# A change to a kernel

A Trainium2 kernel in Tile for eight cores. Each change is traced through the code before it is run; then its result is given, and at the end why.

## The reference

~~~python
import math
import jax, jax.numpy as jnp
from jax import lax
import numpy as np
D_MODEL = 1024
BATCH = 1
SEQ = 512
DEPTH = 2
N_META = 16
N_A = DEPTH // 2
N_B = DEPTH - N_A
N_HEADS = 8
HEAD_DIM = D_MODEL // N_HEADS
D_FF = 2816
CONV_WIDTH = 3
BLOCK = 128
PAD = (-N_META) % BLOCK
LN_EPS = 1e-5
DEEPNORM_ALPHA = (2 * DEPTH) ** 0.25
DEEPNORM_BETA = (8 * DEPTH) ** -0.25
NEG_INF = -1e30
kernel_name = "yoco_shortconv_fox_macaron_deepnorm"
def layer_norm(x, g, b):
    xf = x.astype(jnp.float32)
    mu = jnp.mean(xf, axis=-1, keepdims=True)
    var = jnp.mean(jnp.square(xf - mu), axis=-1, keepdims=True)
    y = (xf - mu) * lax.rsqrt(var + LN_EPS) * g.astype(jnp.float32) + b.astype(jnp.float32)
    return y.astype(x.dtype)
def swiglu(x, wg, wu, wd):
    return (jax.nn.silu(x @ wg) * (x @ wu)) @ wd
def short_conv(x, w_in, w_conv, w_out):
    bgate, cgate, val = jnp.split(x @ w_in, 3, axis=-1)
    u = cgate * val
    y = lax.conv_general_dilated(
        u, w_conv[:, None, :].astype(u.dtype),
        window_strides=(1,), padding=[(CONV_WIDTH - 1, 0)],
        dimension_numbers=("NWC", "WIO", "NWC"),
        feature_group_count=D_MODEL)
    return (bgate * y) @ w_out
def shared_kv(h, kv_w, f_bias):
    bsz, L, _ = h.shape
    kvf = h @ kv_w
    k = kvf[..., :D_MODEL].reshape(bsz, L, N_HEADS, HEAD_DIM)
    v = kvf[..., D_MODEL:2 * D_MODEL].reshape(bsz, L, N_HEADS, HEAD_DIM)
    f_logit = (kvf[..., 2 * D_MODEL:] + f_bias).astype(jnp.float32)
    log_f = jax.nn.log_sigmoid(f_logit)
    pad4 = ((0, 0), (PAD, 0), (0, 0), (0, 0))
    k = jnp.pad(k, pad4).transpose(0, 2, 1, 3)
    v = jnp.pad(v, pad4).transpose(0, 2, 1, 3)
    log_f = jnp.pad(log_f, ((0, 0), (PAD, 0), (0, 0)))
    c = jnp.cumsum(log_f, axis=1).transpose(0, 2, 1)
    return k, v, c
def forgetting_attention(h, w_q, w_o, k, v, c):
    bsz, L, _ = h.shape
    Lp = L + PAD
    n_blocks = Lp // BLOCK
    scale = 1.0 / math.sqrt(HEAD_DIM)
    q = (h @ w_q).reshape(bsz, L, N_HEADS, HEAD_DIM)
    q = jnp.pad(q, ((0, 0), (PAD, 0), (0, 0), (0, 0))).transpose(0, 2, 1, 3)
    k_pos = jnp.arange(Lp)
    def one_block(i):
        start = i * BLOCK
        qb = lax.dynamic_slice_in_dim(q, start, BLOCK, axis=2)
        cq = lax.dynamic_slice_in_dim(c, start, BLOCK, axis=2)
        s = jnp.einsum("bhqd,bhkd->bhqk", qb, k).astype(jnp.float32) * scale
        s = s + cq[..., :, None] - c[..., None, :]
        q_pos = start + jnp.arange(BLOCK)
        mask = (k_pos[None, :] <= q_pos[:, None]) & (k_pos[None, :] >= PAD)
        s = jnp.where(mask, s, NEG_INF)
        p = jax.nn.softmax(s, axis=-1)
        return jnp.einsum("bhqk,bhkd->bhqd", p.astype(v.dtype), v)
    o = lax.map(one_block, jnp.arange(n_blocks))
    o = o.transpose(1, 0, 3, 2, 4).reshape(bsz, Lp, D_MODEL)[:, PAD:]
    return o @ w_o
def setup_float32(seed: int = 0) -> dict:
    key = jax.random.key(0)
    ks = jax.random.split(key, 20)
    f32 = jnp.float32
    def nrm(k, shape, scale):
        return jax.random.normal(k, shape, f32) * scale
    d_s = D_MODEL ** -0.5
    f_s = D_FF ** -0.5
    x = nrm(ks[0], (BATCH, SEQ, D_MODEL), 1.0)
    meta = nrm(ks[1], (N_META, D_MODEL), 1.0)
    ffn1_wg = nrm(ks[2], (DEPTH, D_MODEL, D_FF), d_s)
    ffn1_wu = nrm(ks[3], (DEPTH, D_MODEL, D_FF), d_s)
    ffn1_wd = nrm(ks[4], (DEPTH, D_FF, D_MODEL), f_s * DEEPNORM_BETA)
    ffn2_wg = nrm(ks[5], (DEPTH, D_MODEL, D_FF), d_s)
    ffn2_wu = nrm(ks[6], (DEPTH, D_MODEL, D_FF), d_s)
    ffn2_wd = nrm(ks[7], (DEPTH, D_FF, D_MODEL), f_s * DEEPNORM_BETA)
    ln_gain = 1.0 + nrm(ks[8], (DEPTH, 3, D_MODEL), 0.02)
    ln_bias = nrm(ks[9], (DEPTH, 3, D_MODEL), 0.02)
    conv_w_in = nrm(ks[10], (N_A, D_MODEL, 3 * D_MODEL), d_s)
    conv_w = nrm(ks[11], (N_A, CONV_WIDTH, D_MODEL), CONV_WIDTH ** -0.5)
    conv_w_out = nrm(ks[12], (N_A, D_MODEL, D_MODEL), d_s * DEEPNORM_BETA)
    w_k = nrm(ks[13], (D_MODEL, D_MODEL), d_s)
    w_v = nrm(ks[14], (D_MODEL, D_MODEL), d_s * DEEPNORM_BETA)
    w_f = nrm(ks[15], (D_MODEL, N_HEADS), d_s * 0.5)
    kv_w = jnp.concatenate([w_k, w_v, w_f], axis=1)
    f_bias = 3.0 + nrm(ks[16], (N_HEADS,), 0.5)
    attn_w_q = nrm(ks[17], (N_B, D_MODEL, D_MODEL), d_s)
    attn_w_o = nrm(ks[18], (N_B, D_MODEL, D_MODEL), d_s * DEEPNORM_BETA)
    return {"x": x, "meta": meta,
            "ffn1_wg": ffn1_wg, "ffn1_wu": ffn1_wu, "ffn1_wd": ffn1_wd,
            "ffn2_wg": ffn2_wg, "ffn2_wu": ffn2_wu, "ffn2_wd": ffn2_wd,
            "ln_gain": ln_gain, "ln_bias": ln_bias,
            "conv_w_in": conv_w_in, "conv_w": conv_w, "conv_w_out": conv_w_out,
            "kv_w": kv_w, "f_bias": f_bias,
            "attn_w_q": attn_w_q, "attn_w_o": attn_w_o}
def reference_float32(x, meta, ffn1_wg, ffn1_wu, ffn1_wd, ffn2_wg, ffn2_wu, ffn2_wd,
              ln_gain, ln_bias, conv_w_in, conv_w, conv_w_out, kv_w, f_bias,
              attn_w_q, attn_w_o):
    bsz = x.shape[0]
    h = jnp.concatenate(
        [jnp.broadcast_to(meta.astype(x.dtype)[None], (bsz, N_META, D_MODEL)), x], axis=1)
    k_sh = v_sh = c_sh = None
    for l in range(DEPTH):
        h = layer_norm(DEEPNORM_ALPHA * h + 0.5 * swiglu(h, ffn1_wg[l], ffn1_wu[l], ffn1_wd[l]),
                       ln_gain[l, 0], ln_bias[l, 0])
        if l < N_A:
            mix = short_conv(h, conv_w_in[l], conv_w[l], conv_w_out[l])
        else:
            j = l - N_A
            mix = forgetting_attention(h, attn_w_q[j], attn_w_o[j], k_sh, v_sh, c_sh)
        h = layer_norm(DEEPNORM_ALPHA * h + mix, ln_gain[l, 1], ln_bias[l, 1])
        h = layer_norm(DEEPNORM_ALPHA * h + 0.5 * swiglu(h, ffn2_wg[l], ffn2_wu[l], ffn2_wd[l]),
                       ln_gain[l, 2], ln_bias[l, 2])
        if l == N_A - 1:
            k_sh, v_sh, c_sh = shared_kv(h, kv_w, f_bias)
    return h[:, N_META:]
_drawn_inputs = setup_float32
def setup_float32(seed=0):
    import zlib
    import numpy as np
    out = dict(_drawn_inputs(seed))
    spreads = {}
    factors = {'meta': 10.935, 'f_bias': 26.624, 'attn_w_q': 2.986}
    for name, (base, spread) in spreads.items():
        noise = np.random.default_rng([zlib.crc32(name.encode()), seed]).standard_normal(out[name].shape)
        drawn = base * np.exp(spread * noise) if base else spread * noise
        out[name] = __import__('jax').numpy.asarray(drawn.astype(out[name].dtype))
    for name, factor in factors.items():
        out[name] = (out[name] * factor).astype(out[name].dtype)
    return out
def setup_inputs():
    return {k: jnp.asarray(v).astype(jnp.bfloat16) for k, v in setup_float32(0).items()}
def reference(**inputs):
    out = reference_float32(**{k: v.astype(jnp.float32) for k, v in inputs.items()})
    return jax.tree.map(lambda v: v.astype(jnp.bfloat16), out)
~~~

## The kernel

This version passes the check below. Parts that the changes do not touch are left out, as marked.

~~~python
from concourse import mybir
import concourse.bass as bass
from concourse.masks import make_identity, make_causal_mask
CORES = ("core_a", "core_b", "hbm")
def input_shard_spec():
    return {
        "ffn1_wg": (None, None, CORES),
        "ffn1_wu": (None, None, CORES),
        "ffn1_wd": (None, CORES, None),
        "ffn2_wg": (None, None, CORES),
        "ffn2_wu": (None, None, CORES),
        "ffn2_wd": (None, CORES, None),
        "conv_w": (None, None, CORES),
        "conv_w_out": (None, CORES, None),
        "attn_w_q": (None, None, CORES),
        "attn_w_o": (None, CORES, None),
        "f_bias": (CORES,),
    }
GROUPS = [list(range(8))]
ALPHA = 4.0 ** 0.25
EPS = 1e-5
FT = ((0, 128), (128, 128), (256, 96))
SEED = -1.8343391965361263e-20
C3, CA, CB, CC = -0.31380043, 2.525840348338506, -1.675495131029699, 2.764005295886142
DG = ((0, 3), (3, 6), (6, 8))
NCH = 4
T0 = (0, 144, 272, 400)
NS = (144, 128, 128, 128)
NT0 = (18, 16, 16, 16, 8)
LAST = ((0, 0, 16), (1, 0, 16), (2, 0, 16), (3, 0, 8), (3, 8, 8))
KT = [(0, 16), (16, 144), (144, 272), (272, 400), (400, 528)]
BANKS = {"mm": 4, "ln": 1, "tr": 2, "wm": 1}
LOAD_START = 15.0
LOAD_DUTY = 0.42
WARM = 0.8
LNMM = False
NSEMS = 12
KSPLIT = (0,)
def PS(li, c):
    return PAIRS[li][c]
PAIRS = {
    0: (3, 3, 1, 3, 2),
    1: (3, 3, 0, 3, 0),
    2: (3, 2, 3, 3, 2),
    3: (2, 1, 2, 1, 0),
    4: (0, 1, 3, 3, 2),
    5: (3, 3, 0, 0, 0),
}
def SW(li, c):
    return SWAP[li][c]
SWAP = {
    0: (0, 1, 0, 0, 1),
    1: (0, 1, 1, 1, 1),
    2: (0, 1, 1, 1, 1),
    3: (0, 1, 0, 1, 1),
    4: (1, 1, 1, 0, 0),
    5: (1, 1, 1, 0, 0),
}
def DSPLIT(li, c):
    return EARLY[li][c]
EARLY = {
    0: (0, 1, 1, 1, 0),
    1: (0, 0, 0, 0, 0),
    2: (0, 0, 1, 0, 0),
    3: (1, 1, 0, 0, 1),
    4: (0, 0, 0, 0, 0),
    5: (1, 0, 0, 1, 1),
}
def HALF(li, c):
    return HALVES[li][c]
HALVES = {
    0: (0, 0, 0, 0, 0),
    1: (0, 0, 1, 1, 1),
    2: (1, 0, 1, 0, 0),
    3: (1, 0, 0, 0, 0),
    4: (0, 0, 0, 0, 1),
    5: (1, 1, 0, 0, 0),
}
def RS(li, c):
    return False
def PR(li, c):
    return -ORDER[li][c]
ORDER = {
    0: (-6.4, -6.3, 5.5, 5.6, 8.0),
    1: (23.3, 32.5, 48.1, 26.4, 38.2),
    2: (-3.9, 2.8, -2.0, 3.0, 15.9),
    2.6: (13.8, 8.9, 6.1, 21.0, 26.8),
    3: (8.7, 16.5, 19.3, 25.2, 9.7),
    4: (31.2, 39.6, 21.0, 40.4, 45.7),
    5: (48.7, 56.7, 61.4, 78.2, 80.4),
    6: (-17.4, -5.9, -27.9, -30.4, -12.5),
    7: (-2.4, 3.4, -9.7, -30.4, -35.5),
    8: (-12.7, -12.4, -6.6, -40.2, -28.0),
    9: (17.6, 9.0, -22.5, -15.1, 5.8),
    10: (55.1, 0.7, 35.9, 6.8, 38.2),
    11: (-14.2, -12.2, 9.6, -9.2, 19.0),
}
class Plan:
    COLL = (0.55, 0.35)
    def __init__(self):
        self.ops = []
        self.last_w = {}
        self.readers = {}
        self.cur = 0
    def bank(self, kind):
        return {"kind": kind, "ops": [], "tile": None}
    def op(self, eng, dur, fn, r=(), w=(), b=(), prio=None, table=None, release=0.0, kind=None):
        i = len(self.ops)
        deps = set()
        for k in r:
            deps |= self.last_w.get(k, set())
            self.readers.setdefault(k, set()).add(i)
        for k in w:
            deps |= self.last_w.get(k, set()) | self.readers.get(k, set())
            self.last_w[k] = {i}
            self.readers[k] = set()
        deps.discard(i)
        for x in b:
            x["ops"].append(i)
        engs = (eng,) if isinstance(eng, str) else eng
        self.ops.append(dict(i=i, engs=engs, dur=dur, fn=fn, deps=deps, b=b, prio=self.cur if prio is None else prio, table=table, release=release, kind=kind, w=list(w)))
        return i
    @staticmethod
    def lat(a, e, b):
        if b["kind"] == "out":
            return 1.0
        if a["kind"] == "coll":
            return Plan.COLL[1]
        if a["kind"] == "rs":
            return 2.9
        if a["kind"] == "load":
            return 1.0
        if b["kind"] == "rs":
            return 0.25
        pre = Plan.COLL[0] if b["kind"] == "coll" else 0.15
        if e == "PE":
            return 0.0 if "PE" in b["engs"] else 0.2
        return pre
    def schedule(self):
        ops = self.ops
        n = len(ops)
        succ = [[] for _ in range(n)]
        for o in ops:
# ... lines 144 to 146 left out
        for o in reversed(ops):
            i = o["i"]
            tail[i] = (max(o["dur"].values()) if isinstance(o["dur"], dict) else o["dur"]) + max([Plan.lat(o, o["engs"][0], ops[s]) + tail[s] for s in succ[i]], default=0.0)
        pending = [len(o["deps"]) for o in ops]
        ready = [o["release"] for o in ops]
        free = {"PE": 0.0, "DVE": 0.0, "ACT": 0.0, "POOL": 0.0, "DMA": 0.0, "NET": 0.0}
        table = "silu"
        slots = {k: [0.0] * c for k, c in BANKS.items()}
# ... lines 155 to 159 left out
        def alloc_at(o):
            t = 0.0
            for x in o["b"]:
                if "slot" not in x:
                    f = [s for s in slots[x["kind"]] if s is not None]
                    if not f:
                        return None
                    t = max(t, min(f))
            return t
        done = 0
        while done < n:
# ... lines 171 to 181 left out
            t0 = min(t for t, _, _ in opts)
            best = min((x for x in opts if x[0] <= t0 + 1e-9), key=lambda x: (-ops[x[2]]["prio"], -tail[x[2]], x[2]))
            t, e, i = best
            o = ops[i]
# ... lines 186 to 190 left out
            for x in o["b"]:
                if "slot" not in x:
                    s = min((s for s in range(len(slots[x["kind"]])) if slots[x["kind"]][s] is not None), key=lambda s: slots[x["kind"]][s])
                    x["slot"] = s
                    slots[x["kind"]][s] = None
# ... lines 196 to 213 left out
def kernel(tc, ins, outs):
# ... lines 215 to 218 left out
    A = mybir.ActivationFunctionType
    Op = mybir.AluOpType
    X = mybir.AxisListType.X
    V = nc.vector
    S = nc.scalar
    G = nc.gpsimd
# ... lines 225 to 227 left out
        def matmul(self, *a, **k):
            self.last = nc.tensor.matmul(*a, **k)
        def transpose(self, *a, **k):
            self.last = nc.tensor.transpose(*a, **k)
    T = PE()
    SYNC = mybir.DependencyInfo(mybir.DependencyClass.Sync, mybir.DependencyReason.DATA)
    RSQ = (
# ... lines 235 to 240 left out
    P = Plan()
    op = P.op
    def mmt(n, cols):
        return n * max(0.027, cols * 0.000514)
    def ev(cols, rate=0.96):
        return {"ACT": 0.06 + cols / 1200, "DVE": 0.065 + cols / rate / 1000}
    def vt_(cols, rate=0.96):
        return 0.065 + cols / rate / 1000
    with (
        tc.tile_pool(name="w", bufs=1) as wp,
        tc.tile_pool(name="act", bufs=1) as ap,
        tc.tile_pool(name="ps", bufs=1, space=bass.MemoryType.PSUM) as pp,
    ):
        made = {}
        def at(shape, dt, name):
            if name not in made:
                made[name] = ap.tile(shape, dt, name=name)
            return made[name]
        banks = {k: [pp.tile([128, 8, 128], bf, name=f"tr{i}") if k == "tr" else pp.tile([128, 512], f32, name=f"{k}{i}") for i in range(c)]
                 for k, c in BANKS.items()}
        def B(x):
            return banks[x["kind"]][x["slot"]]
        pid = nc.sync.partition_id()
        pidg = nc.gpsimd.partition_id()
        def evac(dst, src, eng):
            if eng == "ACT":
                return S.copy(dst, src)
            return V.tensor_copy(dst, src)
        EV = ("ACT", "DVE")
        load_clock = [0.0]
        started = [0]
        def load(key, us, dst, src, late=True, rel=None):
            if not late and rel is None:
                rel = 1.17 + 0.38 * started[0]
                started[0] += 1
            if late and rel is None:
                rel = LOAD_START + load_clock[0] / LOAD_DUTY
                load_clock[0] += us
            i = op("DMA", us, lambda e: dst and nc.sync.dma_start(out=dst(), in_=src()), w=[key], kind="load", release=rel)
            P.ops[i]["prio"] = (-100 if late else 1000) - i / 1000
            P.ops[i]["late"] = late
        xs = wp.tile([128, 1024], bf, name="xs")
        xo = wp.tile([48, 1024], bf, name="xo")
        ho = wp.tile([128, 3, 8, 16], bf, name="ho")
        xm = wp.tile([16, 1024], bf, name="xm")
        lnp_raw = wp.tile([48, 2, 128], bf, name="lnp_raw")
        cw_raw = wp.tile([128, 3], bf, name="cw_raw")
        fb_raw = wp.tile([128, 1], bf, name="fb_raw")
        s5 = wp.tile([1, 1], f32, name="s5")
        W = {}
        def load_w(name, l, cols, late=True, key=None):
            t = wp.tile([128, 8, cols], bf, name=f"{name}_{l}")
            src = lambda: ins[name][l].rearrange("(k p) f -> p k f", p=128)
            n = 4 if cols > 128 else 1
            for a in range(n):
                ks = slice(a * 8 // n, (a + 1) * 8 // n)
                load((name, l, a), cols * 8 / 1290 / n, lambda ks=ks: t[:, ks], lambda ks=ks: src()[:, ks], late)
            return t, [(name, l, a) for a in range(n)]
        def load_wd(name, l, rel=None):
            t = wp.tile([128, 3, 1024], bf, name=f"{name}_{l}")
            for k, (f0, fn) in enumerate(FT):
                load((name, l, k), 0.6 if k == 2 else 0.79, lambda k=k, fn=fn: t[0:fn, k], lambda f0=f0, fn=fn: ins[name][l, f0:f0 + fn], True, rel and rel + 0.9 * k)
            return t, [(name, l, k) for k in range(3)]
        def load_cols(name, src, offs, tot):
            t = wp.tile([128, 8, tot], bf, name=name)
            b = 0
            for i, (o, n) in enumerate(offs):
                m = 2 if n > 1 else 1
                for a in range(m):
                    ks = slice(a * 8 // m, (a + 1) * 8 // m)
                    load((name, i, a), 0.73 if n > 1 else 0.45, lambda b=b, n=n, ks=ks: t[:, ks, b:b + n],
                         lambda o=o, n=n, ks=ks: src.rearrange("(k p) c -> p k c", p=128)[:, ks, bass.ds(pid * n + o, n)])
                b += n
            return t, [[(name, i, a) for a in range(2 if n > 1 else 1)] for i, (_, n) in enumerate(offs)]
        def load_row(name):
            t = wp.tile([128, 1024], bf, name="r_" + name)
            load((name, 0), 0.8, lambda: t[:], lambda: ins[name][0])
            return t, [(name, 0)]
# ... lines 319 to 350 left out
        ident = wp.tile([128, 128], bf, name="ident")
        make_identity(nc, ident[:])
        onesd = wp.tile([128, 128], bf, name="onesd")
        V.memset(onesd[:], 1.0 / 1024)
        gexp = wp.tile([128, 2, 48, 18], bf, name="gexp")
        bexp = wp.tile([128, 2, 32, 4], bf, name="bexp")
        OF = [wp.tile([128, 32, 4, 2], bf, name=f"of{p}") for p in range(len(LAST))]
        cdiag = wp.tile([128, 3, 128], bf, name="cdiag")
        cmask = wp.tile([128, 128], bf, name="cmask")
        utri = wp.tile([128, 128], f32, name="utri")
        onesf = wp.tile([128, 128], f32, name="onesf")
        ones3 = wp.tile([3, 128], bf, name="ones3")
        fg = wp.tile([128, 6, 5], f32, name="fg")
        pre = wp.tile([128, 6], f32, name="pre")
        fc = wp.tile([128, 5, 3], bf, name="fc")
        fb = wp.tile([128, 1], f32, name="fb")
        ubuf = wp.tile([128, 2 + 528], bf, name="ubuf")
        lng = wp.tile([128, 2, 48], bf, name="lng")
        cw = wp.tile([128, 3], f32, name="cw")
        kT = wp.tile([128, 528], bf, name="kT")
        vt = wp.tile([128, 5, 128], bf, name="vt")
        ct = wp.tile([3, 528], bf, name="ct")
# ... lines 373 to 375 left out
        def setup():
            x = P.bank("tr")
            def tr(e):
                for j in range(2):
                    T.transpose(B(x)[:, j, 0:48], lnp_raw[:, j], ident[0:48, 0:48])
            op("PE", 0.15, tr, r=[("lnp0",), ("lnp1",)], w=["lngp"], b=[x])
            op("DVE", 0.2, lambda e: V.tensor_copy(lng[:], B(x)[:, 0:2, 0:48]), r=["lngp"], w=["lng"], b=[x])
# ... lines 383 to 393 left out
            def rest(e):
                make_causal_mask(nc, cmask[:], -1e30)
                G.memset(onesf[:], 1.0)
                G.memset(utri[:], 1.0)
                G.affine_select(out=utri[:], in_=utri[:], compare_op=Op.is_ge, fill=0.0, base=0, pattern=[[1, 128]], channel_multiplier=-1)
                G.memset(ones3[:], 1.0)
                G.memset(fg[:, 0], 1e30)
                G.memset(pre[:, 0:1], 0.0)
                for p, (_, _, nt) in enumerate(LAST):
                    G.memset(OF[p][:, nt:32], 0.0)
                G.memset(ubuf[:, 0:2], 0.0)
            op("POOL", 1.7, rest, w=["consts"], prio=100)
            op("POOL", 0.1, lambda e: G.tensor_copy(fb[:], fb_raw[:]), r=[("fb_raw",)], w=["fb"])
        def transpose_in(dst, parts):
            for a in (0, 4):
                x = P.bank("tr")
                v = lambda x=x: B(x)[:].rearrange("p k t -> p (k t)").rearrange("p (k t) -> p k t", k=4)
                for src, key, lo, n in parts:
                    def tr(e, src=src, lo=lo, n=n, v=v, a=a):
                        for k in range(4):
                            T.transpose(v()[:, k, lo:lo + n], src[:, (a + k) * 128:(a + k + 1) * 128], ident[0:n, 0:n])
                    op("PE", 0.45 if n > 16 else 0.1, tr, r=[key + ((0,) if n == 16 else (a,))], w=[("trx", a, lo)], b=[x])
                op(EV, ev(576, 1.6), lambda e, a=a, v=v: evac(dst[:, a:a + 4], v()[:, :, 0:144], e), r=[("trx", a, p[2]) for p in parts], w=[("h", 0, a)], b=[x])
        class Rows:
            def __init__(self, tile, flat, keys, lo=0):
                self.tile, self.flat, self.lo, self.keys = tile, flat, lo, keys
            def rhs(self, k):
                return self.tile[:, k, self.lo:] if self.flat else self.tile[:, :, k, :]
        def mm8(x, lo, n, lhs, h, rows=128, ks=range(8), first=True):
            def f(e):
                for k in ks:
                    T.matmul(B(x)[0:rows, lo:lo + n], lhsT=lhs(k), rhs=h.rhs(k), start=(k == 0 and first), stop=(k == 7), skip_group_check=len(ks) < 8)
            return f
        def down(c, li, wfn, wk, rhs, rk, ks, N, nt):
            part = at([128, 64 * NT0[c]], bf, f"part{c}")[:, 0:64 * nt].rearrange("p (s k t) -> p s k t", s=8, k=8)
            for gi, (d0, d1) in enumerate(DG):
                x = P.bank("mm")
                def mm(e, d0=d0, d1=d1, x=x, ks=ks, first=True):
                    for d in range(d0, d1):
                        for i, (k, kn) in enumerate(ks):
                            T.matmul(B(x)[:, (d - d0) * N:(d - d0 + 1) * N], lhsT=wfn(k, kn, d), rhs=rhs(k, kn), start=(first and d == d0 and i == 0), stop=(k == last), skip_group_check=True)
# ... lines 435 to 446 left out
        def third(c, l, wg, wu, wk, h, dst, keys, x):
            f0, fn = FT[2]
            def mm(e):
                for k in range(8):
                    for j, w in enumerate((wg, wu)):
                        T.matmul(B(x)[:, j * fn:(j + 1) * fn], lhsT=h.rhs(k), rhs=w[:, k, f0:f0 + fn], start=(k == 0 and j == 0), stop=(k == 7), skip_group_check=True)
# ... lines 453 to 461 left out
                op("DVE", vt_(fn), lambda e: V.scalar_tensor_tensor(out=sg[:], in0=th[:], scalar=1.0, in1=gp(), op0=Op.add, op1=Op.mult),
                   r=[("p2", c), ("tht", c % 2)], w=[("sgt", c)], b=[x])
            op("DVE", vt_(fn), lambda e: V.scalar_tensor_tensor(out=at_[:], in0=sg[:], scalar=0.5 if l == 0 else 0.25, in1=up(), op0=Op.mult, op1=Op.mult),
               r=[("p2", c), ("sgt", c)], w=[("actt", c)], b=[x])
# ... lines 466 to 468 left out
        def ffn(c, li, l, s, h, N, nt, whole=None, t0=0):
# ... lines 470 to 507 left out
                        op("DVE", vt_(cols), lambda e, src=src, fl=fl: V.scalar_tensor_tensor(
                            out=fl(act), in0=fl(sg), scalar=0.5 if l == 0 else 0.25, in1=src(), op0=Op.mult, op1=Op.mult),
                            r=pk + [("sg", c, pi)], w=[("act", c, pi)], b=[x])
# ... lines 511 to 516 left out
                        op("DVE", vt_(cols), lambda e, src=src, fl=fl: V.scalar_tensor_tensor(
                            out=fl(sg), in0=fl(th), scalar=1.0, in1=src(), op0=Op.add, op1=Op.mult),
                            r=pk + [("th", c % 2, pi)], w=[("sg", c, pi)], b=[x])
            return down(c, li, lambda k, kn, d: wd[0:kn, k, d * 128:(d + 1) * 128], wdk, rhs, [("act", c, 0), ("act", c, 1)],
                        [(i, fn) for i, (_, fn) in enumerate(FT)], N, nt)
        def exchange(c, nt, dst, src, r, w, tile, part=None, **pat):
            sem = sems[2 * c + ("repeat" in pat)]
            rs = "reduce" in pat
            def go(e):
                inc = cc.remote_dma_broadcast_einops(dst(), src(), remote_sem=sem, **pat)
                cc.wait_inc(sem, inc, acquire=[tile[:]], acquire_for_writing=[part] if rs else [])
            if not rs:
                op("DMA", 0.0456 * nt, go, r=r, w=w, kind="coll")
                return
            told = sems[8 + c]
            word = FLAGS[c]
            def tell(e):
                inc = cc.remote_dma_broadcast_einops(word[:], part[0:16, 0, :, 0], remote_sem=told, repeat="R p f -> S p R f")
                cc.wait_inc(told, inc, acquire=[word[:], part])
            op("DMA", 0.05, tell, r=r, w=[("word", c)], kind="coll")
            op("NET", 0.05, go, r=r + [("word", c)], w=w + r, kind="rs")
        def reduce_ln(c, li, part, nt, hres, hk, final=False):
# ... lines 539 to 548 left out
                op("DVE", vt_(n), lambda e: V.scalar_tensor_tensor(
                    out=y, in0=hres, scalar=ALPHA, in1=recv[:, 0:n].rearrange("p (k t) -> p k t", k=8), op0=Op.mult, op1=Op.add),
                   r=[("rsum", c), hk], w=[("y", c)])
# ... lines 552 to 558 left out
                    op("DVE", vt_(m * n, 1.92), lambda e, m=m: V.tensor_tensor(out=recv[:, 0:m, 0:n], in0=recv[:, 0:m, 0:n], in1=recv[:, m:2 * m, 0:n], op=Op.add),
                       r=[("recv", c)], w=[("recv", c)])
                def sm8(e):
                    for r in range(m):
                        T.matmul(B(x)[:, 0:n], lhsT=ident[:], rhs=recv[:, r, 0:n], start=(r == 0), stop=(r == m - 1))
                if m > 1:
                    op("PE", mmt(m, n), sm8, r=[("recv", c)], w=[("sum", c)], b=[x])
                op("DVE", vt_(n), lambda e: V.scalar_tensor_tensor(
                    out=y, in0=hres, scalar=ALPHA, in1=(B(x)[:, 0:n] if m > 1 else recv[:, 0, 0:n]).rearrange("p (k t) -> p k t", k=8), op0=Op.mult, op1=Op.add),
                   r=[("sum", c) if m > 1 else ("recv", c), hk], w=[("y", c)], b=[x] if m > 1 else [])
            def sq(e):
                if e == "ACT":
                    S.activation(yy[:, :, 1], y, A.Square)
                else:
                    V.tensor_tensor(out=yy[:, :, 1], in0=y, in1=y, op=Op.mult)
# ... lines 574 to 579 left out
                op("DVE", vt_(n, 1.92), lambda e: V.tensor_tensor(out=ys[:], in0=yy[:, 0:4], in1=yy[:, 4:8], op=Op.add), r=yk, w=[("ys", c)])
                yk = [("ys", c)]
            def stats(e):
                for k in range(ym):
                    T.matmul(st(0, 2), lhsT=onesd[:], rhs=ys[:, k].rearrange("p a t -> p (a t)"), start=(k == 0), stop=(k == ym - 1))
# ... lines 585 to 589 left out
            K = lambda *a: [("lnk", c) + (i,) for i in a]
            op("ACT", 0.07, lambda e: S.activation(sm[:, 0], st(0, 1), A.Square), r=[("st", c)], w=K("m2"), b=[x])
            op("DVE", 0.09, lambda e: V.scalar_tensor_tensor(out=sm[:, 1], in0=st(1, 2), scalar=EPS, in1=sm[:, 0], op0=Op.add, op1=Op.subtract),
               r=[("st", c)] + K("m2"), w=K("v"), b=[x])
            op("DVE", vt_(n), lambda e: V.tensor_tensor(out=z[:, 0], in0=y, in1=bc(st(0, 1)), op=Op.subtract), r=[("st", c), ("y", c)], w=K("z0"), b=[x])
            op("DVE", vt_(n, 1.9), lambda e: V.tensor_tensor(out=z[:, 1], in0=z[:, 0], in1=gk(0), op=Op.mult), r=K("z0") + [("gexp", 0, li)], w=K("z1"))
# ... lines 596 to 600 left out
                op("DVE", 0.085, lambda e: V.tensor_scalar(out=sm[:, 2].bitcast(i32), in0=sm[:, 1].bitcast(i32), scalar1=1, scalar2=-1,
                                                          op0=Op.logical_shift_right, op1=Op.bitwise_xor), r=K("v"), w=K("r"))
                for o_, a, sc, b, p0, p1, rr, ww in RSQ:
                    op("DVE", 0.09, lambda e, o_=o_, a=a, sc=sc, b=b, p0=p0, p1=p1: V.scalar_tensor_tensor(
                        out=sm[:, o_], in0=sm[:, a], scalar=sc, in1=sm[:, b], op0=p0, op1=p1), r=K(*rr), w=K(ww))
# ... lines 606 to 611 left out
            op("DVE", vt_(n), lambda e: V.scalar_tensor_tensor(out=zr, in0=bc(sm[:, 5]), scalar=1.0 if short else SEED * C3, in1=z[:, 1], op0=Op.mult, op1=Op.mult),
               r=K("rs", "z1"), w=zk)
# ... lines 614 to 616 left out
            op("DVE", vt_(n, 1.9), lambda e: V.tensor_tensor(out=hs[:], in0=zr, in1=gk(1), op=Op.add),
               r=K("zr") + [("gexp", 1, li)], w=[("hs", c, li % 2)])
            return hs
        def gather(c, li, hs, nt, flat=False):
            if flat:
                hT = HFLAT[c]
                dst, pat = hT[:, :, 0:8 * nt].rearrange("p k (r t) -> p k r t", r=8), "R p k t -> S p k R t"
                key = ("hF", c)
            else:
                hT = HT[c, li % 2]
                dst, pat = hT[:, :, :, 0:nt], "R p k t -> S p R k t"
                key = ("hT", c, li % 2)
            exchange(c, nt, lambda: dst, lambda: hs[:], [("hs", c, li % 2)], [key], hT, repeat=pat)
            return Rows(hT[:, :, 0:8 * nt] if flat else hT if nt == NT0[c] else hT[:, :, :, 0:nt], flat, [key])
# ... lines 631 to 638 left out
                    op("DVE", vt_(N), lambda e: V.tensor_tensor(out=ubuf[:, 2 + t0:2 + t0 + N], in0=sb[:, 0], in1=B(xs_[1])[:, 0:N], op=Op.mult),
                       r=[("cs", c, 0), ("cp", c, 1)], w=[("ub", c)], b=[xs_[1]])
# ... lines 641 to 643 left out
            def taps(e):
                for j in range(3):
                    T.matmul(B(x)[:, 0:N], lhsT=cdiag[:, j], rhs=ubuf[:, t0 + j:t0 + j + N], start=(j == 0), stop=(j == 2))
            op("PE", mmt(3, N), taps, r=[("cdiag", j) for j in range(3)] + ["consts", ("ub", c)] + ([("ub", c - 1)] if c else []), w=[("cy", c)], b=[x])
            zc = at([128, 1, N], bf, f"zc{c}")
            op("DVE", vt_(N), lambda e: V.tensor_tensor(out=zc[:, 0], in0=sb[:, 1], in1=B(x)[:, 0:N], op=Op.mult), r=[("cs", c, 1), ("cy", c)], w=[("zc", c)], b=[x])
            return down(c, li, lambda k, kn, d: wcout[:, d * 128:(d + 1) * 128], wcout_k, lambda k, kn: zc[0:kn, k], [("zc", c)], [(0, 128)], N, nt)
        def kv(c, h, N):
# ... lines 652 to 656 left out
            for j, a, b in tiles:
                y = P.bank("mm")
                def mm(e, a=a, b=b, y=y):
                    for k in range(8):
                        T.matmul(B(y)[0:b - a, 0:129], lhsT=h.tile[:, k, a:b], rhs=wkv[:, k, 128:257], start=(k == 0), stop=(k == 7))
                op("PE", mmt(8, 129), mm, r=wkv_k[1] + wkv_k[2] + h.keys, w=[("pv", j)], b=[y])
                op("DVE", 0.07, lambda e, a=a, b=b, j=j, y=y: V.tensor_scalar(
                    out=fg[0:b - a, 0, j:j + 1], in0=B(y)[0:b - a, 128:129], scalar1=fb[0:b - a, 0:1], scalar2=None, op0=Op.add),
                   r=[("pv", j), "consts", "fb"], w=[("fcol", j)], b=[y])
                op(EV, ev(128), lambda e, a=a, b=b, j=j, y=y: evac(vt[0:b - a, j], B(y)[0:b - a, 0:128], e), r=[("pv", j)], w=[("vt", j)], b=[y])
        def forget(j0, j1):
# ... lines 668 to 670 left out
            F = lambda *a: [("f", i, j0) for i in a]
            op("DVE", 0.08, lambda e: V.scalar_tensor_tensor(out=t[:, 1], in0=t[:, 0], scalar=-1.0, in1=t[:, 0], op0=Op.mult, op1=Op.max),
               r=[("fcol", j) for j in range(j0, j1)], w=F(1))
            op("ACT", 0.1, lambda e: S.activation(t[:, 2], t[:, 1], A.Exp, scale=-1.0), r=F(1), w=F(2), table=("exp",))
            def y0(e):
                V.tensor_scalar(out=t[:, 3], in0=t[:, 2], scalar1=-0.306852819, scalar2=1.0, op0=Op.mult, op1=Op.add)
                V.tensor_tensor(out=t[:, 3], in0=t[:, 3], in1=t[:, 2], op=Op.mult)
            op("DVE", 0.3, y0, r=F(2), w=F(3))
            op("ACT", 0.1, lambda e: S.activation(t[:, 1], t[:, 3], A.Exp), r=F(3), w=F(1, 8), table=("exp",))
            def halley(e):
                V.scalar_tensor_tensor(out=t[:, 4], in0=t[:, 2], scalar=1.0, in1=t[:, 1], op0=Op.add, op1=Op.subtract)
                V.scalar_tensor_tensor(out=t[:, 5], in0=t[:, 2], scalar=1.0, in1=t[:, 1], op0=Op.add, op1=Op.add)
                V.reciprocal(t[:, 5], t[:, 5])
                V.scalar_tensor_tensor(out=t[:, 3], in0=t[:, 0], scalar=0.0, in1=t[:, 3], op0=Op.min, op1=Op.subtract)
                V.scalar_tensor_tensor(out=t[:, 4], in0=t[:, 4], scalar=-2.0, in1=t[:, 5], op0=Op.mult, op1=Op.mult)
                V.tensor_tensor(out=t[:, 4], in0=t[:, 4], in1=t[:, 3], op=Op.add)
            op("DVE", 1.1, halley, r=F(2, 3, 8), w=F(4))
            op("DVE", 0.08, lambda e: V.tensor_tensor_scan(out=pre[:, j0 + 1:j1 + 1], data0=onesf[:, 0:n], data1=t[:, 4], initial=pre[:, j0:j0 + 1], op0=Op.mult, op1=Op.add),
               r=F(4) + ["consts", ("pre", j0)], w=[("pre", j1)])
            def cum(e):
                T.matmul(B(x)[:, j0:j1], lhsT=utri[:], rhs=t[:, 4], start=True, stop=False)
                T.matmul(B(x)[:, j0:j1], lhsT=onesf[:], rhs=pre[:, j0:j1], start=False, stop=True)
            op("PE", 0.5, cum, r=["consts", ("pre", j1)] + F(4), w=F(5), b=[x])
            def chain(e):
                ps = B(x)[:, j0:j1]
                V.tensor_scalar(out=fc[:, j0:j1, 0], in0=ps, scalar1=-1.0, scalar2=None, op0=Op.mult)
                V.scalar_tensor_tensor(out=t[:, 5], in0=ps, scalar=-1.0, in1=fc[:, j0:j1, 0], op0=Op.mult, op1=Op.subtract)
                V.tensor_copy(fc[:, j0:j1, 1], t[:, 5])
                V.tensor_tensor(out=fc[:, j0:j1, 2], in0=t[:, 5], in1=fc[:, j0:j1, 1], op=Op.subtract)
            op("DVE", 0.8, chain, r=F(5), w=F(6), b=[x])
            def tr(e):
                for j in range(j0, j1):
                    T.transpose(B(y)[0:3, j - j0], fc[:, j], ident[:])
            op("PE", 0.07 * n, tr, r=F(6), w=F(7), b=[y])
            def out_(e):
                a = j0
                if j0 == 0:
                    V.tensor_copy(ct[:, 0:16], B(y)[0:3, 0, 0:16])
                    a = 1
                V.tensor_copy(ct[:, KT[a][0]:KT[j1 - 1][1]].rearrange("p (j t) -> p j t", t=128), B(y)[0:3, a - j0:n])
            op("DVE", vt_(128 * n) + (0.08 if j0 == 0 else 0), out_, r=F(7), w=[("ct", j) for j in range(j0, j1)], b=[y])
        def attn(c, li, h, nt):
            P.cur = PR(li, c)
            N = 128
            x = P.bank("mm")
            op("PE", mmt(8, N), mm8(x, 0, N, lambda k: wq[:, k], h), r=wq_k + h.keys, w=[("pq", c)], b=[x])
            qT = at([128, N], bf, f"qT{c}")
            def scaled(e):
                if e == "ACT":
                    S.mul(qT[:], B(x)[:, 0:N], 128.0 ** -0.5)
                else:
                    V.tensor_scalar(out=qT[:], in0=B(x)[:, 0:N], scalar1=128.0 ** -0.5, scalar2=None, op0=Op.mult)
            op(EV, ev(N), scaled, r=[("pq", c)], w=[("qT", c)], b=[x])
            nj = c + 2
            nk = KT[nj - 1][1]
# ... lines 726 to 728 left out
            scs = []
            for gi, js in enumerate(groups):
                sc = P.bank("mm")
                lo, hi = KT[js[0]][0], KT[js[-1]][1]
                def score(e, sc=sc, lo=lo, hi=hi, js=js):
                    T.matmul(B(sc)[:, 0:hi - lo], lhsT=qT[:], rhs=kT[:, lo:hi], start=True, stop=False, skip_group_check=True)
                    T.matmul(B(sc)[:, 0:hi - lo], lhsT=ones3[:], rhs=ct[:, lo:hi], start=False, stop=js[-1] != nj - 1, skip_group_check=True)
                    if js[-1] == nj - 1:
                        T.matmul(B(sc)[:, hi - lo - 128:hi - lo], lhsT=ident[:], rhs=cmask[:], start=False, stop=True, skip_group_check=True)
                op("PE", mmt(1, 2 * (hi - lo)) + 0.27, score, r=[("qT", c), "consts"] + [("ct", j) for j in js] + [("kT", max(0, j - 1)) for j in js], w=[("sc", c, gi)], b=[sc])
                op("DVE", vt_(hi - lo), lambda e, sc=sc, lo=lo, hi=hi, gi=gi: V.tensor_reduce(
                    out=sm[:, gi:gi + 1], in_=B(sc)[:, 0:hi - lo], axis=X, op=Op.max, negate=True), r=[("sc", c, gi)], w=[("mx", c, gi)], b=[sc])
                scs.append((sc, lo, hi))
            two = len(groups) == 2
            mk = [("mx", c, 0)]
            if two:
                op("DVE", 0.07, lambda e: V.tensor_tensor(out=sm[:, 2:3], in0=sm[:, 0:1], in1=sm[:, 1:2], op=Op.min), r=[("mx", c, 0), ("mx", c, 1)], w=[("mx", c, 2)])
                mk = [("mx", c, 2)]
            nmax = sm[:, 2:3] if two else sm[:, 0:1]
            for gi, (sc, lo, hi) in enumerate(scs):
                op("ACT", 0.1 + (hi - lo) / 1200, lambda e, sc=sc, lo=lo, hi=hi, gi=gi: S.activation(
                    p[:, lo:hi], B(sc)[:, 0:hi - lo], A.Exp, bias=nmax, accum_out=sm[:, 3 + gi:4 + gi]), r=mk + [("sc", c, gi)], w=[("p", c, gi)], b=[sc], table=("exp",))
            pk = [("p", c, gi) for gi in range(len(groups))]
            def recip(e):
                if two:
                    V.tensor_tensor(out=sm[:, 5:6], in0=sm[:, 3:4], in1=sm[:, 4:5], op=Op.add)
                V.reciprocal(sm[:, 6:7], sm[:, 5:6] if two else sm[:, 3:4])
            def norm(e):
                if e == "ACT":
                    S.mul(p[:, 0:nk], p[:, 0:nk], sm[:, 6:7])
                else:
                    V.tensor_scalar(out=p[:, 0:nk], in0=p[:, 0:nk], scalar1=sm[:, 6:7], scalar2=None, op0=Op.mult)
            op("DVE", 0.2 if two else 0.1, recip, r=pk, w=[("rc", c)])
            op(("DVE", "ACT"), {"DVE": vt_(nk, 2.5), "ACT": 0.06 + nk / 1200}, norm, r=[("rc", c)], w=[("pn", c)])
            t = P.bank("tr")
            pT = at([128, 5, 128], bf, f"pT{c}")
            def tr(e):
                for j in range(nj):
                    a, b = KT[j]
                    T.transpose(B(t)[0:b - a, j], p[:, a:b], ident[:])
            op("PE", mmt(nj, 128) + 0.2, tr, r=[("pn", c)], w=[("pt", c)], b=[t])
            op("ACT", 0.17, lambda e: S.copy(pT[0:16, 0], B(t)[0:16, 0]), r=[("pt", c)], w=[("pT", c, 0)], b=[t])
            op(EV, ev(128 * (nj - 1), 1.6), lambda e: evac(pT[:, 1:nj], B(t)[:, 1:nj], e), r=[("pt", c)], w=[("pT", c, 1)], b=[t])
            po = P.bank("mm")
            def pv(e):
                for j in range(nj):
                    kn = KT[j][1] - KT[j][0]
                    T.matmul(B(po)[:, 0:128], lhsT=vt[0:kn, j], rhs=pT[0:kn, j], start=(j == 0), stop=(j == nj - 1))
            op("PE", mmt(nj, 128) + 0.2, pv, r=[("pT", c, 0), ("pT", c, 1)] + [("vt", j) for j in range(nj)], w=[("po", c)], b=[po])
            oT = at([128, 1, N], bf, f"oT{c}")
            op(EV, ev(128), lambda e: evac(oT[:, 0], B(po)[:, 0:128], e), r=[("po", c)], w=[("oT", c)], b=[po])
            return down(c, li, lambda k, kn, d: wo[:, d * 128:(d + 1) * 128], wo_k, lambda k, kn: oT[0:kn, k], [("oT", c)], [(0, 128)], N, nt)
        def emit(p, o, c, t0, nt):
            t = P.bank("mm")
            m = 4 * nt
            def tr(e):
                for j in range(2):
                    T.matmul(B(t)[:, j * 128:(j + 1) * 128], lhsT=o[:, :, :, j].rearrange("p t k -> p (t k)"), rhs=ident[:], start=(j == 0), stop=False, skip_group_check=True)
                    T.matmul(B(t)[:, j * 128:(j + 1) * 128], lhsT=bexp[:, j].rearrange("p t k -> p (t k)"), rhs=ident[:], start=False, stop=True, skip_group_check=True)
            op("PE", 0.27, tr, r=[("o", p), "bexp"], w=[("ot", p)], b=[t])
            osb = at([m, 2, 128], bf, f"osb{p}")
            op(EV, ev(256), lambda e: evac(osb[:].rearrange("p j f -> p (j f)"), B(t)[0:m, 0:256], e), r=[("ot", p)], w=[("osb", p)], b=[t])
            od = OD[p]
            odv = od[0:m].rearrange("p k n -> p (k n)")[:, 0:2048].rearrange("p (r f) -> p r f", r=8)
            exchange(p, nt, lambda: odv, lambda: osb[:].rearrange("p j f -> p (j f)"), [("osb", p)], [("od", p)], od, repeat="R p f -> S p R f")
            dst = out[0, c * 128:(c + 1) * 128].rearrange("(r t) d -> r t d", r=8)[:, t0:t0 + nt].rearrange("r t (k f) -> (t k) r f", k=4)
            outs_.append(lambda e: nc.sync.dma_start(out=dst, in_=odv))
        CS = range(NCH)
        RECV = [wp.tile([128, 8, 8 * nt], bf, name=f"recv{c}") for c, nt in enumerate(NT0)]
        HT = {(c, li % 2): wp.tile([128, 8, 8, NT0[c]], bf, name=f"hT{c}_{li}") for c in CS for li in (0, 3)}
        HFLAT = [wp.tile([128, 8, NS[c]], bf, name=f"hF{c}") for c in CS]
        OD = [wcin, W["g", 0, 2][0], W["u", 0, 2][0], W["g", 1, 1][0], W["u", 1, 1][0]]
        RSUM = [wp.tile([128, 8 * NT0[c]], bf, name=f"rsum{c}") for c in CS]
        outs_ = []
        h = [None] * NCH
        hs = [None] * NCH
        FLAGS = [wp.tile([16, 8, 8], bf, name=f"word{c}") for c in CS]
        shared = [t[:] for t in OD + RECV + RSUM + FLAGS + list(HT.values()) + HFLAT]
        parts_ = [at([128, 64 * NT0[c]], bf, f"part{c}")[:] for c in range(5)]
        with tc.collective(replica_groups=GROUPS, shared_outs=shared, shared_ins=parts_, sems=NSEMS) as cc:
            sems = list(cc.sems)
            setup()
            P.cur = PR(0, 0)
            parts = [(xm[:], ("xm",), 0, 16), (xs[:], ("xs", 0), 16, 128)]
            transpose_in(HFLAT[0], parts)
            h[0] = Rows(HFLAT[0], True, [("h", 0, a) for a in (0, 4)])
            r0 = at([128, 8, 18], bf, "hs0_1_18")
            op("POOL", 0.25, lambda e, r0=r0: G.tensor_copy(r0[:], HFLAT[0][:, :, bass.ds(pidg * 18, 18)]), r=h[0].keys, w=[("hs", 0, 1)])
            hs[0] = r0
            turn = P.bank("ln")
            tv = lambda: B(turn)[:].bitcast(bf).rearrange("p (k t) -> p k t", k=8)[:, :, 0:48]
            def tr_own(e):
                for k in range(8):
                    T.transpose(tv()[:, k], xo[:, k * 128:(k + 1) * 128], ident[0:48, 0:48])
            op("PE", 0.25, tr_own, r=[("xo",)], w=["own"], b=[turn])
            op(EV, ev(384, 1.6), lambda e: evac(ho[:].rearrange("p c k t -> p k c t"), tv().rearrange("p k (c t) -> p k c t", c=3), e),
               r=["own"], w=[("hs", c, 1) for c in CS[1:]], b=[turn])
            for c in CS[1:]:
                P.cur = PR(0, c)
                hs[c] = ho[:, c - 1]
                h[c] = gather(c, -1, hs[c], 16, flat=True)
            for c in CS:
                P.cur = PR(0, c)
# ... lines 832 to 835 left out
            for c in CS:
                part = conv(c, 1, h[c], NS[c], NT0[c])
                hs[c] = reduce_ln(c, 1, part, NT0[c], hs[c][:], ("hs", c, 0))
                h[c] = gather(c, 1, hs[c], NT0[c], flat=True)
            for c in CS:
                part = ffn(c, 2, 0, 2, h[c], NS[c], NT0[c])
                hs[c] = reduce_ln(c, 2, part, NT0[c], hs[c][:], ("hs", c, 1))
                h[c] = gather(c, 2, hs[c], NT0[c], flat=True)
            for c in CS:
                kv(c, h[c], NS[c])
# ... lines 846 to 853 left out
                elif c == 3:
                    forget(3, 5)
                hx = Rows(h[c].tile, True, h[c].keys, 16 if c == 0 else 0)
                part = ffn(c, 3, 1, 1, hx, 128, 16)
                hs[c] = reduce_ln(c, 3, part, 16, hres[:], hk)
                h[c] = gather(c, 3, hs[c], 16)
            for c in CS:
                part = attn(c, 4, h[c], 16)
                hs[c] = reduce_ln(c, 4, part, 16, hs[c][:], ("hs", c, 1))
                h[c] = gather(c, 4, hs[c], 16, flat=True)
            for p, (c, t0, nt) in enumerate(LAST):
                hx = h[c] if nt == 16 else Rows(h[c].tile.rearrange("p k (r t) -> p r k t", r=8)[:, :, :, t0:t0 + nt], False, h[c].keys)
                part = ffn(p, 5, 1, 2, hx, 8 * nt, nt, h[c] if c == 3 else None, t0)
                o = reduce_ln(p, 5, part, nt, hs[c][:, :, t0:t0 + nt], ("hs", c, 0), final=True)
                emit(p, o, c, t0, nt)
            P.cur = PR(5, 4)
            op("ACT", 0.07, lambda e: S.activation(s5[:], s5[:], A.Sqrt), r=[("part", 3, 0), ("part", 4, 0), ("th", 0, 0), ("th", 1, 0), ("sgt", 3)], w=["s5", "lasttable"], table=("sqrt",))
            for p, f in enumerate(outs_):
                held = p in (2, 3)
                i = op("DMA", 0.05 * LAST[p][2], f, r=[("od", p)] + ([("osb", 4)] if held else []), kind="out", prio=-50)
                P.ops[i]["held"] = held
            order = P.schedule()
            when = lambda o: P.start[o["i"]] if o["kind"] != "load" else max(0.0, P.start[o["i"]] - 1.4) if o["late"] else 0.0
            posts = sorted((when(P.ops[i]), i) for i in order)
            pe = [i for i in order if P.placed[i] == "PE"]
            fill = {}
            for a, b in zip(pe, pe[1:]):
                gap = P.start[b] - P.end[a]
                if gap > 0.15 and P.start[a] > 10.0:
                    fill[a] = min(int((gap - 0.1) * WARM / 0.066), 40)
            ET = mybir.EngineType
            with tc.manual_schedule(engines={ET.PE, ET.DVE, ET.Activation, ET.SP, ET.Pool}):
                for _, i in posts:
                    o = P.ops[i]
                    r = o["fn"](P.placed[i])
                    for _ in range(fill.get(i, 0)):
                        T.matmul(banks["wm"][0][:, 0:128], lhsT=ident[:], rhs=ident[:], start=True, stop=True, skip_group_check=True)
                    if o["w"] == [("osb", 4)]:
                        turned = r
                    if o.get("held"):
                        tc.add_manual_dep(r.ins, turned.ins.name, SYNC, reason="the last exchange goes first")
                    if o.get("late") and T.last is not None:
                        tc.add_manual_dep(r.ins, T.last.ins.name, SYNC, reason="weights stay out of the way of exchanges")
~~~

## The check

Each version is built for the chip and then run in the instruction-level simulator with its race detector on. The run must end, and the outputs must be finite and agree with the reference within bounds. A version can fail by a data race, a semaphore race, a deadlock, NaN or inf, wrong values, a read of memory that it has not written, or a refusal by the build. The simulator fills memory that was never written with NaN and refuses most reads of bytes that still belong to an earlier tile. Tile gives a tile its slot at its first write; tiles of one tag take their slots in the order in which the code first writes them, while other ready work may be reordered; a deadlock over slots is found when the kernel is built.

## Change 1, to the kernel above

~~~diff
--- before.py
+++ after.py
@@ -39,41 +39,41 @@
 def PS(li, c):
     return PAIRS[li][c]
 PAIRS = {
-    0: (3, 3, 1, 3, 2),
-    1: (3, 3, 0, 3, 0),
-    2: (3, 2, 3, 3, 2),
-    3: (2, 1, 2, 1, 0),
-    4: (0, 1, 3, 3, 2),
+    0: (3, 3, 3, 3, 3),
+    1: (3, 2, 0, 3, 2),
+    2: (3, 3, 2, 3, 2),
+    3: (3, 1, 3, 1, 3),
+    4: (0, 1, 3, 3, 3),
     5: (3, 3, 0, 0, 0),
 }
 def SW(li, c):
     return SWAP[li][c]
 SWAP = {
-    0: (0, 1, 0, 0, 1),
+    0: (0, 0, 0, 1, 1),
     1: (0, 1, 1, 1, 1),
     2: (0, 1, 1, 1, 1),
-    3: (0, 1, 0, 1, 1),
+    3: (1, 1, 0, 1, 0),
     4: (1, 1, 1, 0, 0),
     5: (1, 1, 1, 0, 0),
 }
 def DSPLIT(li, c):
     return EARLY[li][c]
 EARLY = {
-    0: (0, 1, 1, 1, 0),
+    0: (0, 0, 0, 0, 1),
     1: (0, 0, 0, 0, 0),
-    2: (0, 0, 1, 0, 0),
-    3: (1, 1, 0, 0, 1),
+    2: (0, 0, 0, 1, 1),
+    3: (0, 1, 0, 0, 1),
     4: (0, 0, 0, 0, 0),
-    5: (1, 0, 0, 1, 1),
+    5: (1, 0, 0, 1, 0),
 }
 def HALF(li, c):
     return HALVES[li][c]
 HALVES = {
-    0: (0, 0, 0, 0, 0),
+    0: (0, 1, 0, 0, 1),
     1: (0, 0, 1, 1, 1),
     2: (1, 0, 1, 0, 0),
-    3: (1, 0, 0, 0, 0),
-    4: (0, 0, 0, 0, 1),
+    3: (1, 0, 0, 0, 1),
+    4: (0, 0, 0, 0, 0),
     5: (1, 1, 0, 0, 0),
 }
 def RS(li, c):
@@ -81,19 +81,19 @@
 def PR(li, c):
     return -ORDER[li][c]
 ORDER = {
-    0: (-6.4, -6.3, 5.5, 5.6, 8.0),
-    1: (23.3, 32.5, 48.1, 26.4, 38.2),
-    2: (-3.9, 2.8, -2.0, 3.0, 15.9),
-    2.6: (13.8, 8.9, 6.1, 21.0, 26.8),
-    3: (8.7, 16.5, 19.3, 25.2, 9.7),
-    4: (31.2, 39.6, 21.0, 40.4, 45.7),
-    5: (48.7, 56.7, 61.4, 78.2, 80.4),
-    6: (-17.4, -5.9, -27.9, -30.4, -12.5),
-    7: (-2.4, 3.4, -9.7, -30.4, -35.5),
-    8: (-12.7, -12.4, -6.6, -40.2, -28.0),
-    9: (17.6, 9.0, -22.5, -15.1, 5.8),
-    10: (55.1, 0.7, 35.9, 6.8, 38.2),
-    11: (-14.2, -12.2, 9.6, -9.2, 19.0),
+    0: (1.2, 2.6, 8.4, 11.8, 6.6),
+    1: (14.9, 36.2, 39.0, 21.9, 31.3),
+    2: (-8.3, 0.1, -1.8, 4.3, 28.2),
+    2.6: (19.4, 0.4, 1.4, 18.9, 28.3),
+    3: (10.2, 16.5, 16.6, 23.0, 15.7),
+    4: (30.2, 33.3, 12.3, 46.3, 44.3),
+    5: (48.6, 58.7, 69.6, 77.0, 81.7),
+    6: (-16.8, -6.0, -13.6, -25.3, 3.3),
+    7: (-2.7, 2.7, -13.0, -39.9, -32.8),
+    8: (-14.9, -19.8, 3.4, -48.3, -30.6),
+    9: (13.1, 10.1, -33.9, -21.4, 3.6),
+    10: (62.2, -2.0, 39.7, 5.4, 38.5),
+    11: (-12.6, -6.3, 12.9, -8.7, 35.5),
 }
 class Plan:
     COLL = (0.55, 0.35)
@@ -781,16 +781,24 @@
         def emit(p, o, c, t0, nt):
             t = P.bank("mm")
             m = 4 * nt
-            def tr(e):
-                for j in range(2):
+            def tr(t, js):
+                for j in js:
                     T.matmul(B(t)[:, j * 128:(j + 1) * 128], lhsT=o[:, :, :, j].rearrange("p t k -> p (t k)"), rhs=ident[:], start=(j == 0), stop=False, skip_group_check=True)
                     T.matmul(B(t)[:, j * 128:(j + 1) * 128], lhsT=bexp[:, j].rearrange("p t k -> p (t k)"), rhs=ident[:], start=False, stop=True, skip_group_check=True)
-            op("PE", 0.27, tr, r=[("o", p), "bexp"], w=[("ot", p)], b=[t])
             osb = at([m, 2, 128], bf, f"osb{p}")
-            op(EV, ev(256), lambda e: evac(osb[:].rearrange("p j f -> p (j f)"), B(t)[0:m, 0:256], e), r=[("ot", p)], w=[("osb", p)], b=[t])
+            if p == len(LAST) - 1:
+                u = P.bank("mm")
+                for j, (x, e) in enumerate(((t, "ACT"), (u, "DVE"))):
+                    op("PE", 0.135, lambda e, j=j, x=x: tr(x, (j,)), r=[("o", p), "bexp"], w=[("ot", p, j)], b=[x])
+                    op(e, ev(128), lambda e, j=j, x=x: evac(osb[:, j], B(x)[0:m, j * 128:(j + 1) * 128], e), r=[("ot", p, j)], w=[("osb", p, j)], b=[x])
+                ok = [("osb", p, 0), ("osb", p, 1)]
+            else:
+                op("PE", 0.27, lambda e: tr(t, (0, 1)), r=[("o", p), "bexp"], w=[("ot", p)], b=[t])
+                op(EV, ev(256), lambda e: evac(osb[:].rearrange("p j f -> p (j f)"), B(t)[0:m, 0:256], e), r=[("ot", p)], w=[("osb", p)], b=[t])
+                ok = [("osb", p)]
             od = OD[p]
             odv = od[0:m].rearrange("p k n -> p (k n)")[:, 0:2048].rearrange("p (r f) -> p r f", r=8)
-            exchange(p, nt, lambda: odv, lambda: osb[:].rearrange("p j f -> p (j f)"), [("osb", p)], [("od", p)], od, repeat="R p f -> S p R f")
+            exchange(p, nt, lambda: odv, lambda: osb[:].rearrange("p j f -> p (j f)"), ok, [("od", p)], od, repeat="R p f -> S p R f")
             dst = out[0, c * 128:(c + 1) * 128].rearrange("(r t) d -> r t d", r=8)[:, t0:t0 + nt].rearrange("r t (k f) -> (t k) r f", k=4)
             outs_.append(lambda e: nc.sync.dma_start(out=dst, in_=odv))
         CS = range(NCH)
@@ -870,7 +878,7 @@
             op("ACT", 0.07, lambda e: S.activation(s5[:], s5[:], A.Sqrt), r=[("part", 3, 0), ("part", 4, 0), ("th", 0, 0), ("th", 1, 0), ("sgt", 3)], w=["s5", "lasttable"], table=("sqrt",))
             for p, f in enumerate(outs_):
                 held = p in (2, 3)
-                i = op("DMA", 0.05 * LAST[p][2], f, r=[("od", p)] + ([("osb", 4)] if held else []), kind="out", prio=-50)
+                i = op("DMA", 0.05 * LAST[p][2], f, r=[("od", p)] + ([("osb", 4, 1)] if held else []), kind="out", prio=-50)
                 P.ops[i]["held"] = held
             order = P.schedule()
             when = lambda o: P.start[o["i"]] if o["kind"] != "load" else max(0.0, P.start[o["i"]] - 1.4) if o["late"] else 0.0
@@ -888,7 +896,7 @@
                     r = o["fn"](P.placed[i])
                     for _ in range(fill.get(i, 0)):
                         T.matmul(banks["wm"][0][:, 0:128], lhsT=ident[:], rhs=ident[:], start=True, stop=True, skip_group_check=True)
-                    if o["w"] == [("osb", 4)]:
+                    if o["w"] == [("osb", 4, 1)]:
                         turned = r
                     if o.get("held"):
                         tc.add_manual_dep(r.ins, turned.ins.name, SYNC, reason="the last exchange goes first")
~~~

### Trace

1. The hunks, in order.
 - The first hunk changes entries of `PAIRS`, `SWAP`, `EARLY` and `HALVES`.
 - The second changes the numbers in `ORDER`, that is, the priorities that `PR` returns.
 - The third changes `emit`. The helper becomes `tr(t, js)`. For `p == 4` a second "mm" bank `u` is taken, `j=0` goes through `t` and ACT, and `j=1` goes through `u` and DVE. The keys become `("ot", 4, j)` and `("osb", 4, j)`, and `exchange` reads `ok`.
 - The fourth and fifth rename the key of the held output DMAs and of `turned` to `("osb", 4, 1)`.

2. The tables. Are any values outside the old domain? `PAIRS` stays in 0..3, and the other three stay in 0/1. Every row keeps five entries, so `PAIRS[li][c]` with c up to 4 stays in range. The lines in `ffn` and `down` that branch on these values are left out (partly), so nothing is claimed about them beyond the domain. `ORDER` keeps all thirteen keys. It feeds `prio`, which only ranks ready operations; `deps` come from `last_w` and `readers`. Priorities change the order of issue, and hence which physical bank each "mm" request receives. That matters in step 6.

3. The renamed keys. Does any reader still name the old `("osb", 4)`? The held DMAs for p=2 and 3 read `("osb", 4, 1)`, and the comparison `o["w"] == [("osb", 4, 1)]` matches the second evacuation, whose `w` is `[("osb", p, j)]` with j=1. That evacuation is forced to "DVE", so `evac` returns `V.tensor_copy(...)`, an object with `.ins`. The held operations depend on that key, so they are placed later and `turned` is bound before `turned.ins.name` is used. For p=0..3 `ok = [("osb", p)]` matches the writer. Closed by these lines.

4. The exchange of p=4. It sends `osb[:]` whole, [32, 256]. Columns 0:128 are written by ACT under `("osb", 4, 0)` and 128:256 by DVE under `("osb", 4, 1)`, and `ok` lists both. The two copies read different "mm" requests, so ACT and DVE need not share a bank at one moment. `osb[:, j]` has shape [32, 128], equal to `B(x)[0:m, j*128:(j+1)*128]` with m = 32. Closed.

5. Closures and durations. The lambdas bind `j=j, x=x`, and the parameter `e` shadows the loop's `e` harmlessly. `ev(128)` is a dict with both engines, and the printed `tail` line accepts a dict even for a single engine. The line of `schedule` that takes a duration for placing is left out. Slots are taken one operation at a time, and each new matmul operation holds one bank until its own evacuation, so the pair needs no more than two of the four "mm" banks. No cycle appears.

6. The matmul flags. In `tr`, does each bank get a matmul that opens its group?
 - Call `tr(t, (0,))`: j=0, columns 0:128, first matmul `start=(0 == 0)` = True, second `start=False` adds the bias. Right.
 - Call `tr(u, (1,))`: j=1, columns 128:256, first matmul `start=(1 == 0)` = False, second also False. No matmul of this use of `u` has start set.
 - For p=0..3, `tr(t, (0, 1))`: j=0 starts and clears the bits of the whole bank, then j=1 finds its columns clear and overwrites. Right.

 The Trainium skill (PSUM) states that a matmul without `first_mm` adds where the written-bit is set and overwrites where it is clear, that a `first_mm` matmul clears the whole 2 KiB bank on the quadrants it writes, and that VectorE and ScalarE neither set nor clear the bits. So the result of `u` depends on what the last user of that physical bank left in columns 128:256.

7. Which bits are set there? The "mm" banks are reused, and `schedule` picks the free slot with the smallest free time, i.e. the longest idle.
 - A `down` group of p=4 has N = 8·8 = 64. `DG` groups (0,3) and (3,6) write 3·64 = 192 columns, the first matmul with start. Columns 128:192 end with bits set and hold partial sums of the down projection on all 128 partitions.
 - Group (6,8) writes 2·64 = 128 columns after its start, so columns 128:256 have clear bits. If `u` gets this bank, the overwrite is right by luck.
 - A bank last used by `emit` for p=3 holds columns 0:256 written, all set.
 - The `third` bank writes 2·96 = 192 columns, again with 128:192 set.

 Thus most candidate banks make the sum wrong, and one makes it right.

8. A likely order at the end. Call the three down banks of p=4 D0, D1, D2 and the remaining one X. After them the printed requests for "mm" are `emit` p=3 (T3), then t and u of p=4. If T3 comes after the downs it takes X, t takes D0 and u takes D1, whose columns 128:192 are set. If T3 came earlier, t takes X and u takes D0, also set. If both T2 and T3 came after, T2 takes X, T3 takes D0, t takes D1 and u takes D2, which is clear; evacuations finishing out of order could also give D2. Which bank kind `reduce_ln` requests is left out, as are parts of `down` and `schedule`, so the slot is not proved; the printed lines favour a dirty bank.

9. The size of the error. With bits set, `osb[:, 1]` receives the transposed output plus old down sums in up to 64 or 128 columns of 32 partitions. These go by `exchange` into `od` and then to `out`. The stale values are finite numbers that were really written, so neither NaN nor a never-written read arises. Tile sees an ordinary write to a bank whose earlier readers it has ordered, so there is no race. `skip_group_check=True` stands on both matmuls, so a group check has been waived.

10. Weighing. The renamed keys, split halves and new engine choices close. The one fault is `start=(j == 0)` in a call where j is only 1: bank `u` never has its written-bits cleared. It is harmless only if the planner happens to hand `u` a bank with clear bits in columns 128:256. The forecast is finite but wrong values in the last chunk's second feature half, with a real chance of a lucky bank.

Verdict before the run: it gives wrong values (chance of passing: 33 in 100).

### Result

The version gave wrong values.

~~~text
AssertionError: relative error 2.487904e-01 > 2e-2
assert 0.24879037788910793 < 0.02
~~~

## Trying a fix

Step 6 found it: `tr(u, (1,))` never evaluates `start=(j == 0)` as True. The relative error 0.2488 against 2e-2 fits old sums added in columns 128:256. The repair must open a group in each call, whichever bank the planner hands out.

~~~diff
--- before.py
+++ after.py
@@ -784,5 +784,5 @@
             def tr(t, js):
                 for j in js:
-                    T.matmul(B(t)[:, j * 128:(j + 1) * 128], lhsT=o[:, :, :, j].rearrange("p t k -> p (t k)"), rhs=ident[:], start=(j == 0), stop=False, skip_group_check=True)
+                    T.matmul(B(t)[:, j * 128:(j + 1) * 128], lhsT=o[:, :, :, j].rearrange("p t k -> p (t k)"), rhs=ident[:], start=(j == js[0]), stop=False, skip_group_check=True)
                     T.matmul(B(t)[:, j * 128:(j + 1) * 128], lhsT=bexp[:, j].rearrange("p t k -> p (t k)"), rhs=ident[:], start=False, stop=True, skip_group_check=True)
             osb = at([m, 2, 128], bf, f"osb{p}")
~~~

With `start=(j == js[0])`, the call on `u` clears that bank's bits before its bias matmul adds, and the call for `(0, 1)` still starts once, at j=0. No tile, key, dependence or count changes, and `u` is a bank of its own, so no open group is cleared. What remains is a second fault in left-out lines that the new tables reach; that seems unlikely. Chance of passing: 93 in 100.

The patched version passed the check.

The run confirms that a start matmul in each `tr` call removes the wrong values; it was not run on a chip. The patch cures the fault: `u` opens its own group, and the call with both halves still starts once. It gives up nothing of the change, since the two banks and two engines stay. One hunk was tried, so the pass proves it. The printed code shows no second place to mend.

## Why change 1 failed

The Trainium skill's PSUM page decides it: a matmul without `first_mm` adds where the written-bit is set and overwrites where it is clear, and only TensorE changes the bits. Before the change both halves shared one bank, so the start at j=0 also cleared the columns that j=1 then overwrote.

A chip would be harmed too: the page gives this rule as measured on trn2 and says that the chip does not guard it, so stale sums would be added there without an error.

The trace in hindsight. The forecast was right, by the real cause. Step 6 decided it: "No matmul of this use of `u` has start set."

Recounted: N = 8·8 = 64, `down` groups of 192, 192 and 128 columns, `third` 2·96 = 192, m = 4·8 = 32; all hold. Step 8's bank orders rested on left-out lines of `schedule` and `reduce_ln`, as it said. The result settles its doubt in one respect: `u` received a bank with set bits in its columns. Which bank it was remains unknown. Steps 3 to 5 closed the keys, the `exchange` reads and the closures, and step 2 checked only the domain of the tables, since lines of `ffn` and `down` that use them are left out; the patched version keeps all of those, changes only the flag and passes. The "second feature half" of step 10 is to be read as the second 128 of each 256 features, since `dst` splits the 1024 features with `k=4` and `j` picks a half of each group.

To carry over. When a loop of matmuls that shares one PSUM bank is split over two banks, check that the first matmul of the new use of each bank has start set, or that the columns it writes are known to hold zeros or to have clear written-bits; a flag tied to the loop index, such as `j == 0`, leaves the second bank adding onto its last user's sums wherever the bits are still set.
